# A change to a kernel

A Trainium2 kernel in raw Bass. Each change is traced through the code before it is run; then its result is given, and at the end why.

## The inputs

From the reference program:

~~~python
D_MODEL = 1024
BATCH = 1
SEQ = 256
DEPTH = 1
CHUNK = 64
D_SSM = D_MODEL // 2
SSM_GROUP = 16
N_GROUPS = D_SSM // SSM_GROUP
STATE = 64
N_HEADS = 8
HEAD_DIM = 64
D_ATTN = N_HEADS * HEAD_DIM
D_IN = D_SSM + 3 * D_ATTN
D_FF = 4 * D_MODEL
Q_BLOCK = 128
EPS = 1e-6
DT_MIN = 1e-3
DT_MAX = 1e-1
DEPTH_2 = 2
MLA_HEADS = 8
MLA_NOPE = 64
MLA_ROPE = 32
MLA_V = 64
MLA_Q_RANK = 256
MLA_KV_RANK = 128
NSA_HEADS = 8
NSA_KV_HEADS = 2
NSA_HPG = NSA_HEADS // NSA_KV_HEADS
NSA_HD = 64
NSA_ROT = NSA_HD // 4
L_CMP = 32
S_CMP = 16
CMP_HIDDEN = 128
L_SLC = 64
N_SEL = 16
WINDOW = 512
ROPE_THETA = 500000.0
D_FF_2 = 2816
ALPHA = (2 * DEPTH_2) ** 0.25
BETA = (8 * DEPTH_2) ** -0.25
LN_EPS = 1e-5
RMS_EPS = 1e-6
NEG = -1e30
BIG = 1e30
SPLITS = (MLA_Q_RANK, MLA_KV_RANK, MLA_ROPE, NSA_HEADS * NSA_HD, 6 * NSA_KV_HEADS * NSA_HD, 3 * NSA_HEADS, D_MODEL, D_MODEL)
D_IN_2 = sum(SPLITS)
_drawn_inputs = setup_inputs
def setup_inputs(seed=0):
    out = dict(first_inputs(seed))
    for name, value in second_inputs(seed + 1).items():
        if name != "x":
            out[name + "_2"] = value
    return out
def setup_inputs(seed=0):
    import zlib
    import numpy as np
    out = dict(_drawn_inputs(seed))
    spreads = {}
    factors = {'norm_mix': 5.144,
     'A_re': 64.0,
     'A_im': 3.159,
     'log_dt': 3.368,
     'B_re': 4.492,
     'B_im': 4.495,
     'C_re': 4.512,
     'C_im': 4.514,
     'b_glu': 8.0,
     'b_gate': 8.0,
     'norm_mlp': 3.25,
     'norm_final': 2.691,
     'q_norm_g_2': 8.0,
     'kv_norm_g_2': 8.0,
     'cmp_pe_k_2': 8.0,
     'cmp_k_w1_2': 3.432,
     'cmp_k_b1_2': 37.444,
     'cmp_k_w2_2': 3.366,
     'cmp_pe_v_2': 6.732,
     'cmp_v_b1_2': 8.0}
    for name, (base, spread) in spreads.items():
        noise = np.random.default_rng([zlib.crc32(name.encode()), seed]).standard_normal(out[name].shape)
        drawn = base * np.exp(spread * noise) if base else spread * noise
        out[name] = __import__('jax').numpy.asarray(drawn.astype(out[name].dtype))
    for name, factor in factors.items():
        out[name] = (out[name] * factor).astype(out[name].dtype)
    return out
~~~

## The kernel

This version passes the check below. Parts that the changes do not touch are left out, as marked.

~~~python
from contextlib import ExitStack
import numpy as np
import concourse.bass as bass
from concourse import mybir
F32 = mybir.dt.float32
F32R = mybir.dt.float32r
BF16 = mybir.dt.bfloat16
ALU = mybir.AluOpType
ACT = mybir.ActivationFunctionType
AX = mybir.AxisListType
P = 128
T = 256
# ... lines 13 to 63 left out
SLABS1 = FF1 // (2 * P)
# ... lines 65 to 87 left out
def plan():
    slabs, used, last = [], [0, 0, 0], [1, 2]
    def oldest():
        return 3 - sum(last)
    def add(what, part, slot=None):
        if slot is None:
            slot = oldest()
        slabs.append((what, part, slot, used[slot]))
# ... lines 96 to 99 left out
    def mark(name):
        where[name] = len(slabs)
# ... lines 102 to 120 left out
    for i in range(1, SLABS1):
        add("ff1", i, s)
        add("ff2", i - 1, d)
    add("ff2", SLABS1 - 1)
# ... lines 125 to 160 left out
    return slabs, where
def hybrid_ssm_attention_kernel(nc, a, out):
    slabs, where = plan()
    for n, (_, _, slot, _u) in enumerate(slabs):
        assert n == 0 or slabs[n - 1][2] != slot
# ... lines 166 to 168 left out
    for what, part, slot, _u in slabs:
        total[slot] += num_loads(what, part)
        loads_so_far.append(total[slot])
    with ExitStack() as ctx:
# ... lines 173 to 176 left out
        banks = ctx.enter_context(nc.psum_tensor("bank", [P, 8, 512], F32))
        bank = [banks[:, i, :] for i in range(8)]
# ... lines 179 to 208 left out
        earlier = sb("earlier", [P, P], BF16)
# ... lines 210 to 257 left out
        up_half_out, up_sum = sem("up_half_out"), sem("up_sum")
# ... lines 259 to 264 left out
        def chain(eng, count, s, ins):
            count[0] += 1
            ins.then_inc(s, 1)
            eng.wait_ge(s, count[0])
# ... lines 269 to 334 left out
        def sp_slab(sp, n, part=None, more=0):
            what, p0, slot, u = slabs[n]
            part = p0 if part is None else part
            if not (isinstance(more, int) and u + more == 0):
                sp.wait_ge(split[slot], more + u)
            for dst, src in slab_loads(what, part, slot):
                sp.dma_start(dst, src).then_inc(raw_full[slot], 16)
        def slab_pieces(buf, n, halves):
            what, part, slot, _u = slabs[n]
# ... lines 344 to 349 left out
        def act_round(act, n, more=0):
            what, part, slot, u = slabs[n]
            act.wait_ge(raw_full[slot], more * 16 + 16 * loads_so_far[n])
            if not (isinstance(more, int) and u + more == 0):
                act.wait_ge(used[slot], more + u)
# ... lines 355 to 357 left out
        def dve_split(dve, n, more=0):
            what, part, slot, u = slabs[n]
            dve.wait_ge(rounded[slot], more + u + 1)
# ... lines 361 to 363 left out
        def act_round_half(act, n, j):
            _w, _p, slot, u = slabs[n]
# ... lines 366 to 372 left out
        def dve_split_quarter(dve, n, j):
            _w, _p, slot, u = slabs[n]
# ... lines 375 to 381 left out
        def pe_slab(pe, n, more=0):
            slot, u = slabs[n][2:]
            pe.wait_ge(split[slot], more + u + 1)
# ... lines 385 to 404 left out
            for tt in range(NTT):
                pe.wait_ge(seeded, 2 * (j - 1) + tt + 1)
                for half in range(2):
                    mm = rows_part(pe, slot, b0, xh, xl, k0, tt, half)
            mm.then_inc(used[slot], 1)
        def rows_two(pe, b0, j, wait_a, wait_b):
            slot_a, *a = wait_a()
            for half in range(2):
                rows_part(pe, slot_a, b0, *a, 0, half)
            slot_b, *b = wait_b()
            for half in range(2):
                rows_part(pe, slot_b, b0, *b, 0, half).then_inc(tok_half, 1)
            for half in range(2):
                mm = rows_part(pe, slot_a, b0, *a, 1, half)
            mm.then_inc(used[slot_a], 1)
            rows_part(pe, slot_b, b0, *b, 1, 0).then_inc(tok_half, 1)
            if j < J_LAST:
                turn_half(pe, j, 0)
            rows_part(pe, slot_b, b0, *b, 1, 1).then_inc(used[slot_b], 1)
        def ffn_pe(pe, n0, iters, has_up, ih0, j):
            per = 3 if has_up else 2
            def up_half(n, more, b, by_tile=False):
                slot = pe_slab(pe, n, more)
                def upper(f, k):
                    return pe.matmul(two(bank[b + f]), slab_view(wh, slot, KD, WCOLS)[:, k, f * P:(f + 1) * P],
                                     u_parts[:, k, :, :], start=k == 0, stop=False, skip_group_check=True)
                def lower(f, k):
                    return pe.matmul(bank[b + f][:, 0:T], slab_view(wl, slot, KD, WCOLS)[:, k, f * P:(f + 1) * P], uh[:, k, :],
                                     start=False, stop=k == KD - 1, skip_group_check=True)
                for f in range(2):
                    for k in range(KD):
                        upper(f, k)
                    for k in range(KD):
                        mm = lower(f, k)
                    if by_tile and f == 0:
                        mm.then_inc(tile_done, 1)
                mm.then_inc(used[slot], 1)
            def first_gate(n, b):
                slot = pe_slab(pe, n)
                w, v = slab_view(wh, slot, KD, WCOLS), slab_view(wl, slot, KD, WCOLS)
                for tt in range(NTT):
                    c = slice(tt * P, (tt + 1) * P)
                    if tt == 1:
                        turn_half(pe, j - 1, 1)
                    for k in range(KD):
                        if k % 4 == 0:
                            pe.wait_ge(norm_out, parts_count(j - 1, tt, k // 4))
                        for f in range(2):
                            pe.matmul(two(bank[b + f])[:, :, c], w[:, k, f * P:(f + 1) * P], u_parts[:, k, :, c],
                                      start=tt + k == 0, stop=False, skip_group_check=True)
                            mm = pe.matmul(bank[b + f][:, c], v[:, k, f * P:(f + 1) * P], uh[:, k, c], start=False,
                                           stop=k == KD - 1, skip_group_check=True)
                mm.then_inc(used[slot], 1)
            def gate(n, more=0, i=None, b=4):
                if i is not None:
                    pe.wait_ge(gate_sum, i + ih0)
                up_half(n, more, b)
            def down(n, i, more=0):
                slot = pe_slab(pe, n, more)
                pe.wait_ge(hid_ready, i + ih0 + 1)
                rows_pe(pe, slot, 0, hh, hl, 0, j)
            def last_hidden(n, i, xh, xl):
                slot = pe_slab(pe, n)
                pe.wait_ge(hid_ready, i + ih0 + 1)
                return slot, xh, xl, 0
            if not has_up:
                pe.wait_ge(res_copy_act, 2)
            first_gate(n0, 4)
            if has_up:
                up_half(n0 + 1, 0, 6)
            n1 = n0 + (2 if has_up else 1)
            if not has_up:
                pe.wait_ge(res_copy_act, 4)
                gate(n1, b=6)
                down(n1 + 1, 0)
            with pe.Fori(1 if has_up else 2, iters - 1, 1) as i:
                gate(n1, i - 1, i)
                down(n1 + 1, i - 1, i - 1)
                if has_up:
                    up_half(n1 + 2, i - 1, 6)
            n1 += per * (iters - 2)
            gate(n1, 0, iters - 1)
            if has_up:
                up_half(n1 + 1, 0, 6, by_tile=True)
            rows_two(pe, 0, j, lambda: last_hidden(n1 + per - 1, iters - 2, hh, hl),
                     lambda: last_hidden(n1 + per, iters - 1, bh, bl))
        def ffn_split(eng, do, n0, iters, has_up, epilogue, opening, then=None):
# ... lines 492 to 499 stand in the diff
            def turn(i, more, at):
                step(at, "gate", i, more)
                step(at + 1, "down", i - 1, more)
                if has_up:
                    step(at + 2, "up", i, more)
            opening()
            with eng.Fori(2, iters - 2, 1) as i:
                turn(i, i - 1, n1)
            turn(iters - 2, 0, n1 + per * (iters - 3))
            last = n1 + per * (iters - 2)
            do(eng, last + 2)
            epilogue("gate", last, iters - 1, 0)
            if last + 3 < len(slabs):
                do(eng, last + 3)
            if then is not None:
                then("gate", iters - 1)
            if has_up:
                epilogue("up", last + 1, iters - 1, 0)
                if last + 4 < len(slabs):
                    do(eng, last + 4)
            epilogue("down", last + per - 1, iters - 2, 0)
            epilogue("down", last + per, iters - 1, 0)
        def gated_net(j):
            return 2 * ((j - 3) // 3) + (j - 3) % 3 // 2
        gate_z, up_z = gates[:, 0:2, :], gates[:, 2:4, :]
        def halves(b):
            return [banks[:, b:b + 2, h * T:(h + 1) * T] for h in range(2)]
        def seed(act, j, b0, scale, tt):
            if b0 == 4:
                act.wait_ge(bank_zero, (j - 1) // 3 + 1)
            else:
                act.wait_ge(norm_out, parts_count(j - 1, 1, 1))
            if j == 2:
                act.wait_ge(res_copy_act, 4)
            for half in range(2):
                ins = act.activation(two(bank[b0 + 2 * tt + half]), feats(res_tok[:, tt, :], half), ACT.Copy, scale=scale)
            ins.then_inc(seeded, 1)
        def ffn_act_engine(act, n0, iters, has_up, ih0, j, scale):
            def epilogue(what, n, i, more):
                if what == "down":
                    return
                slot, u = slabs[n][2:]
                if what == "up" and isinstance(i, int) and i == iters - 1:
                    act.wait_ge(tile_done, gated_net(j) + 1)
                    act.copy(up_z[:, 0, :], bank[6][:, T:2 * T]).then_inc(tile_half, 1)
                    act.wait_ge(used[slot], more + u + 1)
                    act.copy(up_z[:, 1, :], bank[7][:, T:2 * T]).then_inc(up_half_out, 1)
                    return
                act.wait_ge(used[slot], more + u + 1)
                if what == "up":
                    act.copy(up_z, halves(6)[1]).then_inc(up_half_out, 1)
                    return
                if not (isinstance(i, int) and i == 0):
                    act.wait_ge(hid_ready, i + ih0)
                b = 6 if isinstance(i, int) and i == 1 and not has_up else 4
                act.copy(gate_z, halves(b)[1]).then_inc(gate_half, 1)
            def silu(what, i):
                if what == "gate" and has_up:
                    act.wait_ge(gate_sum, i + ih0 + 1)
                    act.activation(act_out[:, :, :], gate_z, ACT.Silu).then_inc(ffn_act, 1)
            def opening_gated():
                act_round(act, n0 + 3)
                epilogue("gate", n0, 0, 0)
                act_round(act, n0 + 2)
                silu("gate", 0)
                epilogue("up", n0 + 1, 0, 0)
                seed(act, j, 0, scale, 0)
                act_round(act, n0 + 4)
                epilogue("gate", n0 + 2, 1, 0)
                seed(act, j, 0, scale, 1)
                silu("gate", 1)
                act_round(act, n0 + 5)
                epilogue("up", n0 + 4, 1, 0)
                act_round(act, n0 + 6)
            def opening_plain():
                act_round(act, n0 + 2)
                epilogue("gate", n0, 0, 0)
                for tt in range(NTT):
                    seed(act, j, 0, scale, tt)
                epilogue("gate", n0 + 1, 1, 0)
                act_round(act, n0 + 3)
                act_round(act, n0 + 4)
            ffn_split(act, act_round, n0, iters, has_up, epilogue, opening_gated if has_up else opening_plain, then=silu)
        def ffn_dve_engine(dve, n0, iters, has_up, ih0, j):
            def epilogue(what, n, i, more):
                if what == "gate":
                    dve.wait_ge(gate_half, i + ih0 + 1)
                    b = 6 if isinstance(i, int) and i == 1 and not has_up else 4
                    dve.tensor_tensor(gate_z, gate_z, halves(b)[0], ALU.add).then_inc(gate_sum, 1)
                    if has_up or not (isinstance(i, int) and i in (0, iters - 1)):
                        return
                if has_up and what == "down":
                    return
                if not has_up and what == "down":
                    i = i + 1
                    if isinstance(i, int) and i >= iters - 1:
                        return
                if has_up and isinstance(i, int) and i == iters - 1:
                    link = lambda ins: chain(dve, dve_n, dve_chain, ins)
                    dve.wait_ge(ffn_act, i + (ih0 - SLABS1 + 1))
# ... lines 600 to 604 left out
                    dve.wait_ge(up_half_out, i + (ih0 - SLABS1 + 1))
                    dve.tensor_tensor(up_z[:, 1, :], up_z[:, 1, :], bank[7][:, 0:T], ALU.add).then_inc(up_sum, 1)
                    dve.wait_ge(up_sum, i + (ih0 - SLABS1 + 1))
                    dve.tensor_tensor(hid[:, 1, :], act_out[:, 1, :], up_z[:, 1, :], ALU.mult).then_inc(hid_step, 1)
                    dve.wait_ge(hid_step, 2 * i + (2 * ih0 + 1))
                    dve.tensor_copy(bh[:, 1, :], hid[:, 1, :]).then_inc(hid_step, 1)
                    dve.wait_ge(hid_step, 2 * i + (2 * ih0 + 2))
                    dve.tensor_tensor(bl[:, 1, :], hid[:, 1, :], bh[:, 1, :].bitcast(F32), ALU.subtract).then_inc(hid_ready, 1)
                    return
                if has_up:
                    dve.wait_ge(up_half_out, i + (ih0 - SLABS1 + 1))
                    dve.tensor_tensor(up_z, up_z, halves(6)[0], ALU.add).then_inc(up_sum, 1)
                    dve.wait_ge(up_sum, i + (ih0 - SLABS1 + 1))
                    dve.wait_ge(ffn_act, i + (ih0 - SLABS1 + 1))
                    dve.tensor_tensor(hid[:, :, :], act_out[:, :, :], up_z, ALU.mult).then_inc(hid_step, 1)
                else:
                    if what == "down":
                        slot, u = slabs[n][2:]
                        dve.wait_ge(used[slot], more + u + 1)
                    dve.wait_ge(gate_sum, i + ih0 + 1)
                    dve.scalar_tensor_tensor(out=hid[:, :, :], in0=gate_z, scalar=0.0, in1=gate_z,
                                             op0=ALU.max, op1=ALU.mult).then_inc(hid_step, 1)
                dve.wait_ge(hid_step, 2 * i + (2 * ih0 + 1))
                last = isinstance(i, int) and i == iters - 1
                xh, xl = (bh[:, 0:2, :], bl[:, 0:2, :]) if last else (hh[:, :, :], hl[:, :, :])
                dve.tensor_copy(xh, hid[:, :, :]).then_inc(hid_step, 1)
                dve.wait_ge(hid_step, 2 * i + (2 * ih0 + 2))
# ... lines 632 to 649 left out
            ffn_split(dve, dve_split, n0, iters, has_up, epilogue, opening_gated if has_up else opening_plain)
# ... lines 651 to 668 left out
        LAST_SLAB = [None, where["out1"] + 3, where["ffn1"] + 2 * SLABS1 - 1]
# ... lines 670 to 848 left out
        def used_by(n):
            return slabs[n][2], slabs[n][3] + 1
        def wait_used(eng, n):
            slot, c = used_by(n)
            eng.wait_ge(used[slot], c)
# ... lines 854 to 881 left out
        def lin_quarter(pe, n, b, j):
            slot = slabs[n][2]
# ... lines 884 to 891 left out
        def lin_tokens(pe, n, b, c0, width, c, kt=KD, at=0, xa=uh, xb=ul):
            slot = slabs[n][2]
# ... lines 894 to 921 left out
        def b1_sp(sp):
# ... lines 923 to 943 left out
            with sp.Fori(1, SLABS1, 1) as i:
# ... lines 945 to 948 left out
            sp_slab(sp, n0 + 2 * SLABS1 - 1)
# ... lines 950 to 987 left out
        def start_vectors(eng, names):
            for name in names:
# ... lines 990 to 995 left out
                eng.dma_start(rows_in[r0:r0 + src.shape[0], 0:P], src).then_inc(vec_in, 16)
# ... lines 997 to 1245 left out
        def pe_slab1(pe, g, half=None):
            n, b = N_IN1 + g, 4 + g % 2
            slot = slabs[n][2]
# ... lines 1249 to 1265 left out
        def b1_pe(pe):
# ... lines 1267 to 1364 left out
            ffn_pe(pe, N_FFN1, SLABS1, False, 0, 2)
# ... lines 1366 to 1426 left out
        def b1_act(act):
# ... lines 1428 to 1546 left out
            ffn_act_engine(act, N_FFN1, SLABS1, False, 0, 2, 0.5)
            big_act(act, 2, N_FFN1 + 2 * SLABS1 + 1, 1)
        def b1_dve(dve):
# ... lines 1550 to 1634 left out
            ffn_dve_engine(dve, N_FFN1, SLABS1, False, 0, 2)
            big_dve(dve, 2, True, N_FFN1 + 2 * SLABS1 + 1)
# ... lines 1637 to 1767 left out
        def b2_pe(pe, l):
            nj = BIG[("fa", l)]
            ffn_pe(pe, where[("fa", l)], SLABS2, True, SLABS1 + 2 * l * SLABS2, nj)
            n0 = where[("in2", l)]
            first_tokens(pe, n0, 5, nj)
            for i in range(6):
# ... lines 1774 to 1781 left out
                slot = slabs[n][2]
# ... lines 1783 to 1917 left out
            ffn_pe(pe, where[("fb", l)], SLABS2, True, SLABS1 + (2 * l + 1) * SLABS2, nj + 2)
# ... lines 1919 to 1950 left out
        def b2_act(act, l):
            link = lambda ins: chain(act, act_n, act_chain, ins)
            nj = BIG[("fa", l)]
            ffn_act_engine(act, where[("fa", l)], SLABS2, True, SLABS1 + 2 * l * SLABS2, nj, 2 * ALPHA)
# ... lines 1955 to 2042 left out
            ffn_act_engine(act, where[("fb", l)], SLABS2, True, SLABS1 + (2 * l + 1) * SLABS2, nj + 2, 2 * ALPHA)
# ... lines 2044 to 2081 left out
        def b2_dve(dve, l):
# ... lines 2083 to 2085 left out
            ffn_dve_engine(dve, where[("fa", l)], SLABS2, True, SLABS1 + 2 * l * SLABS2, nj)
# ... lines 2087 to 2184 left out
            ffn_dve_engine(dve, where[("fb", l)], SLABS2, True, SLABS1 + (2 * l + 1) * SLABS2, nj + 2)
# ... lines 2186 to 2259 left out
~~~

## The check

Each version is built for the chip and then run in the instruction-level simulator with its race detector on. The run must end, and the outputs must be finite and agree with the reference within bounds. A version can fail by a data race, a semaphore race, a deadlock, NaN or inf, wrong values, a read of memory that it has not written, or a refusal by the build. The simulator fills memory that was never written with NaN and refuses most reads of bytes that still belong to an earlier tile. The race detector takes semaphore waits and drains, with what follows from them, as order. Queue order serves between TensorE's matmuls and transposes, except in the row-tile case below; on another engine it does not order a compute instruction's write after an earlier compute instruction's read, whatever the distance. It also counts as data races, when nothing orders them, two engines on one PSUM bank and 32-partition quadrant, reads included; two matmuls from different row tiles of one tiling mode into one bank and quadrant; and two Pool instructions in which different Q7 cores both read or both write the same 16 partitions, the cores being counted from each operand's start partition. A wait on an engine's compute instruction covers its earlier compute instructions. Most reads of SBUF or PSUM bytes last written under another tensor's name are refused, padding included.

## Change 1, to the kernel above

~~~diff
--- before.py
+++ after.py
@@ -492,8 +492,10 @@
             per = 3 if has_up else 2
             n1 = n0 + per - 1
             def step(n, what, i, more=0):
+                if has_up:
+                    do(eng, n + 2, more)
                 epilogue(what, n, i, more)
-                if n + 2 < len(slabs):
+                if not has_up:
                     do(eng, n + 2, more)
                 if then is not None:
                     then(what, i)
~~~

### Trace

1. The diff has one hunk, in `step` inside `ffn_split`, shared by ACT (`do=act_round`) and DVE (`do=dve_split`).
 - Added: `if has_up: do(eng, n + 2, more)` before `epilogue(what, n, i, more)`. It touches `raw_full`, `used`, `rounded`, `split` and weight slots `wh`/`wl`.
 - Changed: the guard `n + 2 < len(slabs)` becomes `not has_up`. The plain net keeps its order, without the bounds guard.

2. Index range. Steps run only through `turn`. The last is `turn(iters - 2, 0, n1 + per * (iters - 3))`, and `last` is its `at` plus `per`. With per=3 its largest n is last-1, so `n + 2` is last+1. With per=2 it is also last+1. `do(eng, last + 2)`, which follows unguarded, uses a slab at least that high, so the removed guard was always true there. Closed.

3. Which slab held slot(n+2) before? The gated loop has three slabs per trip, and `act_round` and `pe_slab` add one `more` per trip to each slab's own `u`. Three slot counters exist (`used = [0, 0, 0]`), so each slot appears exactly once per trip. The previous tenant of n+2 is therefore n-1. In the plain net `add("ff1", i, s)` / `add("ff2", i - 1, d)` makes it n, which is the net left in its old order.

4. First trip, i=2, more=1, at=n0+2, which with `more` stands for the slabs n0+5 (gate 2), n0+6 (down 1), n0+7 (up 2). ACT's opening ends with `act_round(act, n0 + 6)` after `epilogue("up", n0 + 4, 1, 0)`.
 - Gate step: ACT rounds n0+7, needing n0+4 used. The opening's up epilogue already waited for that.
 - Down step: rounds n0+8, needing n0+5 used. The gated down epilogue returns on both engines, so this order is unchanged.
 - Up step: rounds n0+9 (down 2), needing n0+6 (down 1) used, before ACT copies up 2.
 The DVE opening is left out, so its exact order there is not traced.

5. Can the up step close a cycle? PE reaches down i-1 after gate i. `gate` waits `gate_sum >= i + ih0`, which is the sum for i-1, done in the previous trip. `down(n1+1, i-1)` waits `hid_ready >= i + ih0`, which is hid i-1, done by DVE in its previous up step. Neither needs up i. ACT's round of down i then completes, DVE's `dve.wait_ge(rounded[slot], ...)` passes, and both go on to up i, whose PE work has no bank wait. No cycle.

6. Gate step, middle trip i=5. ACT rounds up 5 after PE used up 4. PE up 4 follows down 3, which needs hid 3; DVE made it in trip 3. DVE waits for that rounding before its gate sum, while ACT issues the rounding before its gate copy. ACT's copy waits `hid_ready >= 5 + ih0`, hid 4, made in DVE's trip 4. The orders match on both engines. Raw loads for n+2 need the split of n-1 (`sp.wait_ge(split[slot], ...)`), issued three steps earlier. Closed.

7. Do early writes to the weight slot race with PE reads? `act.wait_ge(used[slot], more + u)` stands inside `act_round`, and PE increments `used` on the last matmul. DVE's split follows `rounded`, so it inherits that wait. The deleted lead of the epilogue's wait on slab n protected slab n, a different slot. Closed.

8. Did other buffers lean on the old order?
 - `hh`/`hl` for i: DVE waits `up_half_out`, from ACT after `used` of up i; PE issued that after down i-1, and the wait covers earlier matmuls. Still present.
 - `gate_z` and `act_out`: ACT's copy waits `hid_ready`, after the previous silu and product. Still present.
 - `up_z`: ACT waits used(up i), behind down i-1, behind hid i-1.
 - Banks 6 and 7: up i on PE follows down i-1, whose `hid_ready` wait follows `up_sum` and ACT's copy.
 The Trainium skill's Vector page warns that the pipeline drain does not make a same-engine read-after-write safe; the `up_sum` and `hid_step` waits inside the epilogue stay beside their pairs.

9. Semaphore counts. Per engine, each `rounded`, `split`, `gate_half` and `gate_sum` series keeps its number and order of increments; only interleaving between different series changes. A wait value is never skipped.

10. Exit. The last turn's up step does last+1, then `do(eng, last + 2)` needs gate or down slabs already shown reachable, and the later lines are unchanged. PE's final gate waits on the sum for iters-2, made in the last turn. Closed.

11. Forecast: a pass. The riskiest new access is ACT rounding down i into its slot before the up epilogue, closed by `act.wait_ge(used[slot], more + u)`. The cycle it might have formed is broken by hid i-1 being finished in the previous trip. Remaining doubt lies in the omitted DVE opening and split bodies.

Verdict before the run: it passes the check (chance of passing: 93 in 100).

### Result

The version failed with a data race.

~~~text
PsumBankConflict: PSUM bank conflict (core 0): PE WRITE(bank) and the earlier Activation READ(bank) both use PSUM bank 6, partitions 0-31, and nothing orders them: the earlier instruction is Activation instruction #309 and engine PE is only synchronized with Activation instructions through #308.
Prior Instruction I-1142 : ACT TensorCopy wait:S[used0]>=34 out=[dt.float32@gates_set+512:[[4096, 128], [1, 512]]] in=[dt.float32@bank_set+3328:[[4096, 128], [512, 2], [1, 256]]]  update:S[up_half_out]++1
Current Instruction I-6593 :  PE Matmult wait:S[split0]>=35 out=[dt.float32@bank_set+3072:[[4096, 128], [1, 512]]] in=[dt.float32r@u_parts_set:[[4096, 128], [1, 512]], dt.float32r@wh_set:[[6144, 128], [1, 128]]] start_tensor_calc=True stop_tensor_calc=False tile_size=(128, 128) tile_position=(0, 0) 
~~~

## Trying a fix

The message has ACT's up copy, waiting `used0` >= 34 and raising `up_half_out`, reading bank 6, and PE, after `split0` >= 35, writing it with nothing to order the two; PE knows ACT only through #308, the copy is #309. In the loop PE runs gate, down, up, so `down`'s `hid_ready` wait frees bank 6. At the end it runs `gate(n1, 0, iters - 1)`, then `up_half(n1 + 1, 0, 6, by_tile=True)`: the last up is slab last+1, with no down before it. The added `do(eng, n + 2, more)` at n = last-1 rounds and splits that slab before up iters-2 is copied by ACT and summed by DVE; formerly both came first. That both slabs use slot 0 is likely from the left-out plan. PE must wait for both readers. Hid iters-2 follows both, so one `hid_ready` wait on PE serves and keeps the change whole.

~~~diff
--- before.py
+++ after.py
@@ -486,4 +486,5 @@
             gate(n1, 0, iters - 1)
             if has_up:
+                pe.wait_ge(hid_ready, iters - 1 + ih0)
                 up_half(n1 + 1, 0, 6, by_tile=True)
             rows_two(pe, 0, j, lambda: last_hidden(n1 + per - 1, iters - 2, hh, hl),
~~~

The count iters - 1 + ih0 is the one `last_hidden` later asks for hid iters-2. DVE reaches it after waiting `up_half_out` and summing banks 6 and 7, so both reads precede PE's write. That hid needs up iters-2 and gate iters-2, both issued before the wait, and the early round of slab last+1 needs only earlier slab uses, so no cycle appears. The remaining risk is a second fault in the left-out opening or split bodies. Chance of passing: 90 in 100.

The patched version passed the check.

The pass confirms that one `hid_ready` wait on PE closes the race; the patched version was not run on a chip. The moved `do` stays in every step. The wait asks for more than the banks need: the `up_sum` of `iters - 2` already follows both reads, while the finished hidden also orders DVE's product, copy and subtraction, which touch neither bank 6 nor bank 7. The old code ordered as much, since DVE split the last up slab after its whole up epilogue. The shared slot, put down to the left-out plan, is already shown by the message's `used0` and `split0`.

## Why change 1 failed

The deciding rule, stated by the check and by the Trainium skill's PSUM page, is that two engines on one bank and quadrant need an order. Before the change, DVE split the last up slab after `epilogue("up", ...)`, so the wait on `split` in `pe_slab` also proved that the banks had been read. A chip has no interlock there: an overlap raises a collision error and can corrupt the read. Whether timing produces the overlap was not run.

The trace in hindsight. Step 8 went wrong: "Banks 6 and 7: up i on PE follows down i-1, whose `hid_ready` wait follows `up_sum` and ACT's copy." This holds in the `Fori` body and was extended to the last trip unchecked. Step 2 had already found that the moved `do` reaches last+1, exactly the slab at fault.

Step 8's reason for `up_z` fails at the same place; what still protects it is the final gate epilogue on ACT, `act.wait_ge(hid_ready, i + ih0)`, before the last up copy. Step 9 saw that interleaving between series changed, but counted values only and did not ask what a `split` value used to imply about earlier DVE work. Step 10 looked at PE's final gate and not at its final up.

Step 3's tenant rule, that the previous tenant of n+2 is n-1, also fails in the last turn's up step: by the message's counts last+1 follows last-1, slab n itself, in slot 0. Step 7's "a different slot" is false there too, though the `used` wait inside `act_round` still guards the weights. Step 5's absence of a cycle stands, and the patched version bears it out, but its remark that up i has no bank wait was the clue to the race.

To carry over. When a signalling step is moved ahead of accesses or waits on the same engine, list what each waiter on that signal inferred from the old order, and test it separately in each peeled iteration, where the consumer's own order may differ from the loop.
